# A change to a kernel

A Trainium2 kernel in raw Bass. Each change is traced through the code before it is run; then its result is given, and at the end why.

## The inputs

From the reference program:

~~~python
D_MODEL = 1024
BATCH = 1
SEQ = 1024
DEPTH = 1
DEC_BATCH = 8
DEC_SEQ = 4
PAST_LEN = 1024
PAGE_SIZE = 128
N_HEADS = 8
HEAD_DIM = 64
N_KV_HEADS = 2
GROUP = N_HEADS // N_KV_HEADS
NSA_WIDTH = N_HEADS * HEAD_DIM
KV_WIDTH = N_KV_HEADS * HEAD_DIM
CMP_LEN = 32
CMP_STRIDE = 16
CMP_HIDDEN = 128
SLC_BLK = 64
TOP_N = 16
WINDOW = 512
Q_BLOCK = 128
ROPE_THETA = 10000.0
ATTN_SCALE = HEAD_DIM ** -0.5
FORCE_BONUS = 1e4
NEG_INF = -1e30
GMLP_WIDTH = 512
GMLP_GROUPS = 8
GMLP_GROUP_DIM = GMLP_WIDTH // GMLP_GROUPS
GMLP_CHUNK = 128
N_MEM = 256
CROSS_HEADS = 4
CROSS_HEAD_DIM = D_MODEL // CROSS_HEADS
CROSS_SCALE = CROSS_HEAD_DIM ** -0.5
D_FF = -(-8 * D_MODEL // (3 * 256)) * 256
NORM_EPS = 1e-6
IN_SIZES = (NSA_WIDTH, KV_WIDTH, KV_WIDTH, KV_WIDTH, KV_WIDTH, KV_WIDTH, KV_WIDTH, N_HEADS * 3,
            GMLP_WIDTH, GMLP_WIDTH, D_MODEL, D_MODEL)
IN_WIDTH = sum(IN_SIZES)
IN_SPLITS = tuple(sum(IN_SIZES[:i + 1]) for i in range(len(IN_SIZES) - 1))
~~~

The reference program's inputs, by name, type and shape:

~~~text
x_prompt: float32 [1, 1024, 1024]
x_sample: float32 [8, 4, 1024]
mem_prompt: float32 [1, 256, 1024]
cache_cmp_k: float32 [1, 80, 128, 2, 64]
cache_cmp_v: float32 [1, 80, 128, 2, 64]
cache_slc_k: float32 [1, 80, 128, 2, 64]
cache_slc_v: float32 [1, 80, 128, 2, 64]
page_table: int32 [8, 8]
state_win_k: float32 [1, 8, 512, 2, 64]
state_win_v: float32 [1, 8, 512, 2, 64]
cache_mem_k: float32 [1, 8, 256, 4, 256]
cache_mem_v: float32 [1, 8, 256, 4, 256]
g_mix: float32 [1, 1024]
w_in: float32 [1, 1024, 4376]
cmp_pe: float32 [1, 2, 32, 64]
cmp_w1: float32 [1, 2, 32, 64, 128]
cmp_w2: float32 [1, 2, 128, 64]
gmlp_ln_g: float32 [1, 512]
gmlp_ln_b: float32 [1, 512]
gmlp_ws: float32 [1, 8, 128, 128]
gmlp_bs: float32 [1, 8, 128]
w_branch_a: float32 [1, 512, 1024]
w_branch_b: float32 [1, 512, 1024]
w_out: float32 [1, 1024, 1024]
g_cross: float32 [1, 1024]
g_mem: float32 [1, 1024]
w_cq: float32 [1, 1024, 1024]
w_ck: float32 [1, 1024, 1024]
w_cv: float32 [1, 1024, 1024]
w_co: float32 [1, 1024, 1024]
g_ffn: float32 [1, 1024]
w_gate: float32 [1, 1024, 2816]
w_up: float32 [1, 1024, 2816]
w_down: float32 [1, 2816, 1024]
g_final: float32 [1024]
~~~

## The kernel

This version passes the check below. Parts that the changes do not touch are left out, as marked.

~~~python
from contextlib import ExitStack, nullcontext
import numpy as np
import concourse.bass as bass
from concourse import mybir
ALU = mybir.AluOpType
ACT = mybir.ActivationFunctionType
F32 = mybir.dt.float32
F32R = mybir.dt.float32r
I32 = mybir.dt.int32
X = mybir.AxisListType.X
P = 128
D = 1024
KD = D // P
NP = 1024
NB = 8
NS = 4
TS = NB * NS
T = NP + TS
NT = NP // P
# ... lines 20 to 38 left out
def consts():
# ... lines 40 to 51 left out
    seen = (cend[None, None, :] <= (P * np.arange(NT)[None, :, None] + a[:, None, None])).astype(np.float32)
# ... lines 53 to 64 left out
    lane = np.zeros((TS, 8, TS), np.float32)
    for j in range(TS):
        for k in range(TS):
            if j // 4 == k // 4 and j % 4 <= k % 4:
                lane[j, :, k] = 1.0
    return {
# ... lines 71 to 74 left out
        "c_tril": (a[:, None] <= a[None, :]).astype(np.float32),
        "c_lane": lane,
# ... lines 77 to 90 left out
        self.eng, self.sem, self.n = eng, sem, 0
# ... lines 92 to 95 left out
class SplitStream:
    def __init__(self, sb, sem, ctx, name, depth, sets, rounds_on_act=False):
# ... lines 98 to 112 left out
    def round_tile(self, eng, it, step, m, depth):
        eng.wait_ge(self.w_in[m % 2], 16 * step * it + (16 * (m - m % 2) + 32))
        eng.wait_ge(self.done, 3 * step * it + (3 * m + 3))
        if self.rounds_on_act:
            eng.copy(self.w_hi[:, m % 2, 0:depth], self.raw[:, m % 2, 0:depth]).then_inc(self.rounded, 1)
# ... lines 118 to 139 left out
        last = first + tiles - 2
# ... lines 141 to 178 left out
def products(ps, hi, lo, depth=KD):
# ... lines 180 to 184 left out
def build(nc, i, o):
    with ExitStack() as top, nc.allow_non_contiguous_dma(reason="small tables"):
        taken = []
        def sem(name):
            taken.append(nc.alloc_semaphore(name))
            return taken[-1]
# ... lines 191 to 198 left out
        ident = sb(top, "ident", [P, P])
# ... lines 200 to 205 left out
        with ExitStack() as mid:
            qk = sb(mid, "qk", [P, 10, T])
            with ExitStack() as mix:
                hi, lo = halved(mix, "mix")
                uv = sb(mix, "uv", [P, 8, T])
                with ExitStack() as early:
                    gT = early.enter_context(nc.sbuf_tensor("gT", [24, T], F32, side="right"))
                    with ExitStack() as first:
                        xT = first.enter_context(nc.sbuf_tensor("x_first", [P, KD, T], F32, side="right"))
                        load_x(nc, i, sem, sb, banks, xT, ident, ones, gains)
                        project(nc, i, sem, sb, banks, xT, x_kept, hi, lo, qk, uv, gT, gains, G_MIX, ones)
                    vtok = sb(mix, "vtok", [P, NT, 2, P])
                    gates = sb(mix, "gates", [P, NT + 1, 24])
                    rope(nc, i, sem, sb, banks, qk)
                    rows_and_gmlp(nc, i, o, sem, sb, banks, gT, qk, uv, vtok, gates, ident)
                with ExitStack() as att:
                    ck = sb(att, "ck", [P, SRC, CMP])
                    cv = sb(att, "cv", [CMP, SRC, P])
                    compress(nc, i, o, sem, sb, banks, uv, ck, cv, ident)
                    oT = sb(att, "oT", [P, G, T])
                    attend_prompt(nc, i, sem, sb, banks, qk, vtok, gates, ck, cv, oT, ident)
                    attend_sample(nc, i, o, sem, sb, banks, qk, uv, gates, ck, cv, oT, ident)
# ... lines 228 to 235 left out
            with ExitStack() as mem:
                mkT = sb(mem, "mkT", [P, KD, NM])
                mv = sb(mem, "mv", [P, 2, D])
                memory(nc, i, o, sem, sb, banks, mkT, mv, ident, ones, gains, G_MEM)
                ring = sb(mem, "mem_ring", [P, MEM_SLOTS, 2, D])
                ring_in = [sem(f"mem_ring{s}") for s in range(MEM_SLOTS)]
                cross_prompt(nc, i, sem, sb, banks, cqT, qk, mkT, mv, ident, ring, ring_in)
                cross_sample(nc, i, sem, sb, banks, cqT, qk, ident, ring, ring_in)
# ... lines 244 to 249 left out
        finish(nc, i, o, sem, sb, banks, xT, ident)
def load_x(nc, i, sem, sb, banks, xT, ident, ones, gains):
    with ExitStack() as ctx:
# ... lines 253 to 258 left out
        with nc.Block() as block:
            @block.sync
            def _(sp):
                sp.dma_start(ident[:], i["c_ident"]).then_inc(const_in, 16)
                sp.dma_start(xin[0:TS, 2, :], i["x_sample"].rearrange("b s d -> (b s) d")).then_inc(x_in[2], 16)
                with sp.Fori(0, NT // 2) as it:
# ... lines 265 to 270 left out
            def turn(pe, h, s, rows, src):
                for k in range(4):
                    last = pe.transpose(tp[2 * h + s][:, k * P:k * P + rows], src[:, (4 * h + k) * P:(4 * h + k + 1) * P],
                                        ident[0:rows, 0:rows])
                last.then_inc(turned[h], 1)
            @block.tensor
            def _(pe):
# ... lines 278 to 280 left out
                with pe.Fori(0, NT // 2) as it:
# ... lines 282 to 287 left out
                for h in range(2):
                    pe.wait_ge(taken[h], NT + 1)
                    turn(pe, h, 0, TS, xin[0:TS, 2, :])
            def take(eng, h, copy):
                eng.sem_inc(taken[h], 2)
                with eng.Fori(0, NT // 2) as it:
                    for s in range(2):
                        eng.wait_ge(turned[h], 2 * it + s + 3)
                        copy(xT[:, 4 * h:4 * h + 4, bass.ds((2 * it + s) * P, P)],
                             tp[2 * h + s][:].rearrange("p (k c) -> p k c", k=4)).then_inc(taken[h], 1)
                eng.wait_ge(turned[h], NT + 3)
                copy(xT[:, 4 * h:4 * h + 4, NP:T],
                     tp[2 * h][:].rearrange("p (k c) -> p k c", k=4)[:, :, 0:TS]).then_inc(taken[h], 1)
            @block.scalar
            def _(act):
                for n, name in enumerate(("g_mix", "g_cross", "g_mem", "g_ffn")):
                    act.dma_start(gains[:, n, :], i[name][0].rearrange("(k p) -> p k", p=P)).then_inc(const_in, 16)
                take(act, 0, act.copy)
# ... lines 306 to 308 left out
def norm(nc, name, sem, sb, banks, src, dst, width, chunks, gains, g, ones):
    n = width // chunks
    with ExitStack() as ctx:
# ... lines 312 to 314 left out
        ps = banks(ctx, chunks)
        squared, summed, spread, rooted, chain = (sem(f"{name}_{x}") for x in ("squared", "summed", "spread", "rooted", "chain"))
        with nc.Block() as block:
# ... lines 318 to 332 left out
            def _(dve):
# ... lines 334 to 337 left out
                for c in range(chunks):
                    dve.wait_ge(spread, c + 1)
                    ch(dve.tensor_scalar(std[:, c], ps[c][:, 0:n], 1.0 / D, EPS, ALU.mult, ALU.add))
                for c in range(chunks):
                    dve.wait_ge(rooted, c + 1)
                    ch(dve.reciprocal(part[:, c], std[:, c]))
                    for k in range(KD):
                        dve.scalar_tensor_tensor(dst[:, k, c * n:(c + 1) * n], src[:, k, c * n:(c + 1) * n], gains[:, g, k:k + 1],
                                                 part[:, c], ALU.mult, ALU.mult)
class SplitNorm:
    SCRATCH = (KD + CH + 4) * C
    def __init__(self, sem, name, src, hi, lo, gain, ones, ps, scratch):
        self.src, self.hi, self.lo, self.gain, self.ones, self.ps = src, hi, lo, gain, ones, ps
# ... lines 351 to 355 left out
    def scalar(self, act, between=None):
# ... lines 357 to 361 left out
        for c in range(CH):
# ... lines 363 to 370 left out
            for k in range(KD):
                u = KD * c + k
                act.wait_ge(self.scaled, u + 1)
                act.copy(self.hi[:, k, cols(c)], self.h[:, u % 4]).then_inc(self.rounded, 1)
# ... lines 375 to 384 left out
    def vector(self, dve):
# ... lines 386 to 390 left out
        for c in range(CH):
            dve.wait_ge(self.spread, c + 1)
            ch(dve.tensor_scalar(self.part[:, c], self.ps[c][:, 0:C], 1.0 / D, EPS, ALU.mult, ALU.add))
# ... lines 394 to 399 left out
            for k in range(KD):
# ... lines 401 to 403 left out
                dve.scalar_tensor_tensor(self.h[:, u % 4], self.src[:, k, cols(c)], self.gain[:, k:k + 1],
                                         self.part[:, c], ALU.mult, ALU.mult).then_inc(self.scaled, 1)
def project(nc, i, sem, sb, banks, xT, x_kept, hi, lo, qk, uv, gT, gains, g, ones):
    w = i["w_in"][0].rearrange("(k p) n -> p k n", p=P)
    KV, UV, GN = G, G + 6, G + 6 + 8
    with ExitStack() as ctx:
        ps = banks(ctx, 6)
# ... lines 411 to 415 left out
        with nc.Block() as block:
# ... lines 417 to 438 left out
            def _(act):
# ... lines 440 to 444 left out
                st.take_tile(act, 0, 0, GN, lambda n, b, c: act.copy(gT[:, cols(c)], ps[b][0:24, 0:C]))
# ... lines 446 to 449 left out
def rope(nc, i, sem, sb, banks, qk):
    with ExitStack() as ctx:
# ... lines 452 to 455 left out
        ps = banks(ctx, 2)
# ... lines 457 to 459 left out
        with nc.Block() as block:
            @block.sync
            def _(sp):
                for dst, name in ((cos, "c_cos"), (sin, "c_sin"), (rot, "c_rot")):
                    sp.dma_start(dst[:], i[name]).then_inc(table_in, 16)
            @block.tensor
            def _(pe):
                pe.wait_ge(table_in, 48)
                for u, (tile, c) in enumerate(units):
                    if u >= 2:
                        pe.wait_ge(sin_done, u - 1)
                    pe.matmul(ps[u % 2][:, 0:C], rot[:], qk[:, tile, cols(c)], start=True, stop=True).then_inc(rotated, 1)
            @block.gpsimd
            def _(pool):
                pool.wait_ge(table_in, 48)
                for u, (tile, c) in enumerate(units):
                    if u >= 2:
                        pool.wait_ge(done, u - 1)
                    pool.tensor_tensor(t[:, u % 2, 1], qk[:, tile, cols(c)], cos[:, cols(c)], ALU.mult).then_inc(cos_done, 1)
            @block.vector
            def _(dve):
                dve.wait_ge(table_in, 48)
                for u, (tile, c) in enumerate(units):
                    dve.wait_ge(rotated, u + 1)
                    dve.tensor_tensor(t[:, u % 2, 0], ps[u % 2][:, 0:C], sin[:, cols(c)], ALU.mult).then_inc(sin_done, 1)
                    dve.wait_ge(sin_done, u + 1)
                    dve.wait_ge(cos_done, u + 1)
                    dve.tensor_tensor(qk[:, tile, cols(c)], t[:, u % 2, 0], t[:, u % 2, 1], ALU.add).then_inc(done, 1)
                for g in range(4):
                    dve.wait_ge(done, 3 * g + 3)
                    dve.tensor_scalar(qk[:, g, :], qk[:, g, :], HD ** -0.5, None, ALU.mult)
def rows_and_gmlp(nc, i, o, sem, sb, banks, gT, qk, uv, vtok, gates, ident):
    with ExitStack() as ctx:
        ws = sb(ctx, "ws", [P, 8, P])
        wsT = sb(ctx, "wsT", [P, 8, P])
        wlane = sb(ctx, "wlane", [TS, 8, TS])
        tril = sb(ctx, "tril", [P, P])
        lane = sb(ctx, "lane", [TS, 8, TS])
        bias = sb(ctx, "bias", [P, 4, P])
        ln_g = sb(ctx, "ln_g", [P, 512])
        ln_b = sb(ctx, "ln_b", [P, 512])
        kv = sb(ctx, "kv", [P, 2, 6, P])
        gv = sb(ctx, "gv", [TS, 512])
        vn = sb(ctx, "vn", [P, 2, 512])
        sp_t = sb(ctx, "sp_t", [P, 2, 4, P])
        stat = sb(ctx, "stat", [P, 2, 6])
        mom = sb(ctx, "mom", [P, 2, 2])
        dev = sb(ctx, "dev", [P, 2, 2])
        ps = banks(ctx, 8)
        loaded, lane0, lane_in, ws_turned, ws_kept = sem("gm_loaded"), sem("lane0"), sem("lane_in"), sem("ws_turned"), sem("ws_kept")
        a_full, b_full, v_full, s_full = (sem(f"rw_{x}_full") for x in "abvs")
        copied, v_kept, v_rooted, var_ready, chain, vn_ready, s_used = (
# ... lines 512 to 518 stand in the diff
            stored[t % 2] += 6 if t >= 4 else 4
            after.append(stored[t % 2])
        def rows(t):
            return P if t < NT else TS
        def at(t):
            return slice(t * P, t * P + rows(t))
# ... lines 525 to 531 stand in the diff
                for a in range(2):
                    sp.dma_start(bias[HD * a:HD * a + HD], bs[a].partition_broadcast(HD)).then_inc(loaded, 16)
                sp.dma_start(ln_g[:], i["gmlp_ln_g"][0].partition_broadcast(P)).then_inc(loaded, 16)
                sp.dma_start(ln_b[:], i["gmlp_ln_b"][0].partition_broadcast(P)).then_inc(loaded, 16)
                sp.wait_ge(lane0, 1)
                for b in range(NB):
                    for g in range(8):
                        sp.dma_start(wlane[NS * b:NS * b + NS, g, NS * b:NS * b + NS],
                                     i["gmlp_ws"][0, g, 0:NS, 0:NS].rearrange("i j -> j i")).then_inc(lane_in, 16)
            @block.gpsimd
            def _(pool):
                pool.memset(wlane[:], 0.0).then_inc(lane0, 1)
                for name, state in (("new_win_k_s", "state_win_k"), ("new_win_v_s", "state_win_v")):
                    pool.dma_start(o[name][0, :, 0:WIN - NS].rearrange("b t h d -> b (t h d)"),
                                   i[state][0, :, NS:WIN].rearrange("b t h d -> b (t h d)")).then_inc(win_out, 16)
                for t in range(NT + 1):
                    pool.wait_ge(copied, 2 * t + 2)
                    s = t % 2
                    flat = "t h d -> t (h d)"
                    for n, name in enumerate(("cmp_k", "cmp_v", "slc_k", "slc_v", "win_k", "win_v")):
                        if t < NT:
                            if n >= 4 and t < 4:
                                continue
                            dst = o[f"new_{name}_p"][0, 0].rearrange(flat)
                            r0 = t * P - (WIN if n >= 4 else 0)
                            dst = dst[r0:r0 + P]
                        elif n < 4:
                            dst = o[f"new_{name}_s"][0].rearrange("b s h d -> (b s) (h d)")
                        else:
                            dst = o[f"new_{name}_s"][0, :, WIN - NS:WIN].rearrange("b s h d -> b s (h d)")
                        pool.dma_start(dst, kv[0:rows(t), s, n]).then_inc(kv_out[s], 16)
                pool.wait_ge(gv_copied, 1)
                pool.dma_start(o["new_gmlp_v_s"][0].rearrange("b s c -> (b s) c"), gv[:]).then_inc(gv_out, 16)
                pool.wait_ge(gv_out, 16)
                pool.wait_ge(win_out, 32)
                for s in range(2):
# ... lines 568 to 578 stand in the diff
                        pe.wait_ge(v_kept, t - 1)
                        pe.wait_ge(gates_done, t - 1)
                    r = rows(t)
                    a, b, v = ps[t % 2], ps[2 + t % 2], ps[4 + t % 2]
                    for n in range(4):
                        last = pe.transpose(a[0:r, n * P:(n + 1) * P], qk[:, 4 + n, at(t)], ident[:])
                    last.then_inc(a_full, 1)
                    for n in range(2):
                        pe.transpose(b[0:r, n * P:(n + 1) * P], qk[:, 8 + n, at(t)], ident[:])
                    pe.transpose(b[0:r, 256:280], gT[:, at(t)], ident[0:24, 0:24]).then_inc(b_full, 1)
                    for n in range(4):
# ... lines 590 to 595 stand in the diff
                    pe.wait_ge(vn_ready, t + 1)
                    pe.wait_ge(ws_kept, 2)
                    if t >= 2:
                        pe.wait_ge(s_used, t - 1)
                    if t == NT:
                        pe.wait_ge(lane_in, 16 * 64)
                        pe.wait_ge(ws_kept, 3)
                    r = rows(t)
                    for g in range(8):
                        w = wsT[:, g, :] if t < NT else wlane[:, g, :]
                        a = HD * (g % 2)
                        last = pe.matmul(ps[6 + t % 2][a:a + HD, (g // 2) * P:(g // 2) * P + r], vn[0:r, t % 2, g * HD:(g + 1) * HD], w,
                                         start=True, stop=True, skip_group_check=True)
                    last.then_inc(s_full, 1)
            @block.scalar
            def _(act):
                for t in range(NT + 1):
                    r, s = rows(t), t % 2
                    if t >= 2:
                        act.wait_ge(kv_out[s], 16 * after[t - 2])
                    act.wait_ge(a_full, t + 1)
                    act.copy(kv[0:r, s, 0:4].rearrange("p a c -> p (a c)"), ps[s][0:r, :]).then_inc(copied, 1)
                    act.wait_ge(b_full, t + 1)
                    act.copy(kv[0:r, s, 4:6].rearrange("p a c -> p (a c)"), ps[2 + s][0:r, 0:256]).then_inc(copied, 1)
                    act.activation(gates[0:r, t, :], ps[2 + s][0:r, 256:280], ACT.Sigmoid).then_inc(gates_done, 1)
                    act.wait_ge(var_ready, t + 1)
                    act.sqrt(dev[0:r, s, 0:1], dev[0:r, s, 0:1]).then_inc(v_rooted, 1)
            @block.vector
            def _(dve):
                ch = Chain(dve, chain)
                for h in range(2):
                    dve.wait_ge(ws_turned, h + 1)
                    dve.tensor_tensor(wsT[:, 4 * h:4 * h + 4, :], ps[6 + h][:].rearrange("p (g c) -> p g c", g=4),
                                      tril[:].unsqueeze(1).to_broadcast([P, 4, P]), ALU.mult).then_inc(ws_kept, 1)
                dve.wait_ge(lane_in, 16 * 64)
                dve.tensor_tensor(wlane[:], wlane[:], lane[:], ALU.mult).then_inc(ws_kept, 1)
                def layer_norm(t):
                    r, s = rows(t), t % 2
                    v = ps[4 + s][0:r, :]
                    dve.wait_ge(v_full, t + 1)
                    ch(dve.bn_stats(stat[0:r, s], v))
                    ch(dve.bn_aggr(mom[0:r, s], stat[0:r, s]))
                    dve.tensor_scalar(dev[0:r, s, 0:1], mom[0:r, s, 1:2], EPS, None, ALU.add).then_inc(var_ready, 1)
                    if t < NT:
                        dve.wait_ge(copied, 2 * t + 2)
                        dve.tensor_copy(vtok[:, t], kv[:, s, 3:6:2])
                    else:
                        dve.tensor_copy(gv[:], v).then_inc(gv_copied, 1)
                    dve.wait_ge(v_rooted, t + 1)
                    ch(dve.reciprocal(dev[0:r, s, 1:2], dev[0:r, s, 0:1]))
                    if t >= 2:
                        dve.wait_ge(s_full, t - 1)
                    dve.tensor_scalar(vn[0:r, s], v, mom[0:r, s, 0:1], dev[0:r, s, 1:2], ALU.subtract, ALU.mult).then_inc(v_kept, 1)
                    dve.wait_ge(v_kept, t + 1)
                    ch(dve.tensor_tensor(vn[0:r, s], vn[0:r, s], ln_g[0:r], ALU.mult))
                    dve.tensor_tensor(vn[0:r, s], vn[0:r, s], ln_b[0:r], ALU.add).then_inc(vn_ready, 1)
                def spatial(t):
                    r, s = rows(t), t % 2
                    dve.wait_ge(s_full, t + 1)
                    y = ps[6 + s][:].rearrange("p (a c) -> p a c", a=4)
                    if t < NT:
                        dve.tensor_tensor(sp_t[:, s], y, bias[:], ALU.add).then_inc(s_used, 1)
                    else:
                        dve.tensor_tensor(sp_t[:, s, :, 0:TS].rearrange("p a (b i) -> p a b i", b=NB),
                                          y[:, :, 0:TS].rearrange("p a (b i) -> p a b i", b=NB),
# ... lines 661 to 667 stand in the diff
                        layer_norm(t + 1)
                    spatial(t)
def compress(nc, i, o, sem, sb, banks, uv, ck, cv, ident):
    with ExitStack() as ctx:
        w1 = uv[:, 4:8, :].rearrange("p a t -> p (a t)")[:, 0:2 * 16 * P].rearrange("p (k j f) -> p k j f", k=2, j=16)
        w2 = sb(ctx, "w2", [P, 2, HD])
        pe_in = sb(ctx, "pe_in", [P, 2, 16])
        pe_sum = sb(ctx, "pe_sum", [P, 2])
        table = sb(ctx, "table", [1, NB * PAGES], I32)
        page = sb(ctx, "page", [P, 2, 4, 2 * P])
        pairs = sb(ctx, "pairs", [P, 2, SRC, PAIRS])
        hid = sb(ctx, "hid", [P, 2, SRC * CMP])
        ps = banks(ctx, 8)
        loaded, table_in, chain = sem("cmp_loaded"), sem("cmp_table"), sem("cmp_chain")
        page_in = [[[sem(f"page_in{k}{s}{q}") for q in range(2)] for s in range(2)] for k in range(2)]
        turned = [sem(f"pair_turned{k}") for k in range(2)]
        kept = [[sem(f"pair_kept{k}{h}") for h in range(2)] for k in range(2)]
        summed, bias_sum, bias_kept, gelu_done, out_done = (sem(f"cmp_{x}") for x in ("summed", "bsum", "bias", "gelu", "out"))
        rest_kept = sem("cmp_rest")
        halves = [(0, 5), (5, SRC)]
        pools = ("cache_cmp_k", "cache_cmp_v")
        def gather(eng, q):
            eng.wait_ge(table_in, 16)
            for k in range(2):
                rows = i[pools[k]][0].rearrange("g (p a) h d -> g p (a h d)", a=2)
                with eng.Fori(0, NB // 2) as it:
                    for s in range(2):
                        eng.wait_ge(turned[k], 4 * it + 2 * s + 2)
                        if k == 1:
                            eng.wait_ge(turned[0], 4 + 2 * SRC)
                        for j in range(q, PAGES, 2):
                            at = eng.value_load(table[0:1, bass.ds((2 * it + s) * PAGES + j, 1)], min_val=0, max_val=N_POOL - 1)
                            eng.dma_start(page[HD * q:HD * q + HD, s, j // 2],
                                          rows[bass.ds(at, 1)].rearrange("g p c -> (g p) c")).then_inc(page_in[k][s][q], 16)
                if q == 0:
                    eng.wait_ge(turned[k], 2 * NB + 2)
                    own = o[("new_cmp_k_p", "new_cmp_v_p")[k]][0, 0].rearrange("(j p a) h d -> p j (a h d)", a=2, p=P)
                    eng.dma_start(page[:, 0], own).then_inc(page_in[k][0][0], 16)
        with nc.Block() as block:
            @block.sync
            def _(sp):
                sp.dma_start(table[:], i["page_table"].rearrange("(o b) j -> o (b j)", o=1)).then_inc(table_in, 16)
                for k in range(2):
                    sp.dma_start(w1[:, k], i["cmp_w1"][0, k].rearrange("(j a) d f -> (a d) j f", a=2)).then_inc(loaded, 16)
                    sp.dma_start(pe_in[:, k], i["cmp_pe"][0, k].rearrange("(j a) d -> (a d) j", a=2)).then_inc(loaded, 16)
                sp.dma_start(w2[:], i["cmp_w2"][0].rearrange("k f d -> f k d")).then_inc(loaded, 16)
                gather(sp, 0)
            @block.gpsimd
            def _(pool):
                gather(pool, 1)
            @block.tensor
            def _(pe):
                def turn(k, s):
                    for a in range(2):
                        for j in range(4):
                            last = pe.transpose(ps[2 * a + s][:, j * P:(j + 1) * P], page[:, s, j, P * a:P * a + P], ident[:])
                        last.then_inc(turned[k], 1)
                for k in range(2):
# ... lines 726 to 739 left out
                    if k == 0:
                        pe.wait_ge(loaded, 16 * 5)
# ... lines 742 to 769 left out
            def keep(eng, h, copy):
                for k in range(2):
                    eng.sem_inc(kept[k][h], 2)
                    with eng.Fori(0, NB // 2) as it:
                        for s in range(2):
                            eng.wait_ge(turned[k], 4 * it + 2 * s + h + 5)
                            for hh in range(2):
                                last = copy(pairs[HD * h:HD * h + HD, hh, bass.ds(2 * it + s, 1), :].rearrange("p a t -> p (a t)"),
# ... lines 778 to 780 left out
                    for hh in range(2):
                        last = copy(pairs[HD * h:HD * h + HD, hh, NB, :], ps[2 * h][HD * hh:HD * hh + HD, :])
# ... lines 783 to 800 left out
            def _(act):
                keep(act, 0, act.copy)
# ... lines 803 to 809 left out
def attend_prompt(nc, i, sem, sb, banks, qk, vtok, gates, ck, cv, oT, ident):
    BOTH = 2 * CMP
    with ExitStack() as ctx:
        diag = sb(ctx, "diag", [P, P])
        far = sb(ctx, "far", [P, P])
        seen = sb(ctx, "seen", [P, NT, CMP])
        hidden = sb(ctx, "hidden", [P, NT, CMP])
# ... lines 817 to 828 left out
        ps = banks(ctx, 4)
        wide = [ctx.enter_context(nc.psum_tensor(f"scores{k}", [P, 1024], F32)) for k in range(2)]
        loaded, cleared, both_ready, cv_in = sem("mask_in"), sem("at_cleared"), sem("at_ck_both"), sem("at_cv_both")
# ... lines 832 to 834 left out
        units = [(t, None, None, "cmp") if n < 0 else (t, n // 4, n // 2 % 2, ("sel", "win")[n % 2])
                 for t in range(NT) for n in range(-1, 16)]
# ... lines 837 to 849 left out
        with nc.Block() as block:
            @block.sync
            def _(sp):
                for dst, name in ((diag, "c_diag"), (far, "c_far"), (seen, "c_seen"), (hidden, "c_hidden")):
                    sp.dma_start(dst[:], i[name]).then_inc(loaded, 16)
# ... lines 855 to 858 left out
            def _(pool):
# ... lines 860 to 864 left out
                for u, (t, g, h, kind) in enumerate(units):
# ... lines 866 to 871 left out
                    pool.tensor_scalar(scale[:, u % 2], ident[:], factor[:, u % 4:u % 4 + 1], gates[:, t, j:j + 1], ALU.mult, ALU.mult).then_inc(scaled, 1)
            @block.tensor
            def _(pe):
# ... lines 875 to 892 left out
                def turn(u):
# ... lines 894 to 898 left out
                    for n, b0, b1 in group_list(u):
                        if n >= 2:
                            pe.wait_ge(pt_free[n % 2], n // 2)
                        for b in range(b0, b1):
                            at = slice((b - b0) * P, (b - b0 + 1) * P)
                            if kind == "cmp":
                                last = pe.transpose(ps[n % 2][0:BOTH, at], probs[:, u % 2, b * BOTH:(b + 1) * BOTH], ident[:])
# ... lines 906 to 913 left out
                    if kind == "sel" and h == 0:
                        if t or g >= 2:
                            pe.wait_ge(out_kept, G * t + g - 1)
                        if g == 0:
                            n = first_group[17 * t]
                            pe.wait_ge(pt_free[n % 2], n // 2 + 1)
                        pe.matmul(out[:, 0:P], cv_both[:], c_turned[:, t % 2, g], start=True, stop=False, skip_group_check=True)
                    k0 = 0 if kind == "sel" else max(t - 4, 0)
                    for n, b0, b1 in group_list(u):
                        pe.wait_ge(pt_free[n % 2], n // 2 + 1)
                        for b in range(b0, b1):
                            last = pe.matmul(out[HD * h:HD * h + HD, 0:P], vtok[:, k0 + b, int(kind == "win"), HD * h:HD * h + HD], turned[:, u % 2, b],
                                             start=False, stop=last_of_group(u) and b == blocks(u) - 1, tile_position=(0, HD * h),
                                             skip_group_check=True)
                    last.then_inc(pv, 1)
                pe.wait_ge(loaded, 64)
                pe.wait_ge(both_ready, 2)
                scores(0)
                pe.wait_ge(cv_in, 32)
                for u in range(len(units)):
                    if u + 1 < len(units):
                        scores(u + 1)
                    turn(u)
                    if u > 0:
                        values(u - 1)
                values(len(units) - 1)
            def empty(eng, copy, which, u):
                for n, b0, b1 in group_list(u):
                    if n % 2 == which:
                        eng.wait_ge(pt, n + 1)
                        if u >= 3:
                            eng.wait_ge(pv, heads_done(u - 2))
                        if units[u][3] == "cmp":
                            dst, r = c_turned[:, units[u][0] % 2], BOTH
                        else:
                            dst, r = turned[:, u % 2, b0:b1, :], P
                        copy(dst.rearrange("p b c -> p (b c)"), ps[n % 2][0:r, 0:(b1 - b0) * P]).then_inc(pt_free[which], 1)
            @block.scalar
            def _(act):
                def exp(u):
                    act.wait_ge(peak, u + 1)
                    if u >= 2:
                        act.wait_ge(pt, first_group[u - 1])
                    if units[u][3] == "cmp":
                        act.activation(probs[:, u % 2, 0:8 * CMP], cs[:].rearrange("p h n -> p (h n)"), ACT.Exp).then_inc(expd, 1)
                    else:
                        n = blocks(u) * P
                        act.activation(probs[:, u % 2, 0:n], wide[u % 2][:, 0:n], ACT.Exp, bias=mx[:, u % 4:u % 4 + 1],
                                       accum_out=total[:, u % 4:u % 4 + 1]).then_inc(expd, 1)
                def keep(u):
                    t, g, _, _ = units[u]
                    act.wait_ge(pv, heads_done(u))
# ... lines 966 to 974 stand in the diff
            @block.vector
            def _(dve):
                ch = Chain(dve, chain)
                def peaks(u):
                    t, _, _, kind = units[u]
                    s = wide[u % 2]
                    dve.wait_ge(score, u + 1)
                    if kind == "cmp":
                        ch(dve.tensor_tensor(cs[:], s[:, 0:8 * CMP].rearrange("p (h n) -> p h n", h=8),
                                             hidden[:, t].unsqueeze(1).to_broadcast([P, 8, CMP]), ALU.add))
                        ch(dve.tensor_reduce(cmx[:], cs[:], X, ALU.max))
                        dve.tensor_tensor(cs[:], cs[:], cmx[:].unsqueeze(2).to_broadcast([P, 8, CMP]), ALU.subtract).then_inc(peak, 1)
                        return
                    n = blocks(u) * P
                    ch(dve.tensor_tensor(s[:, n - P:n], s[:, n - P:n], diag[:], ALU.add))
                    if kind == "win" and t >= 4:
                        ch(dve.tensor_tensor(s[:, 0:P], s[:, 0:P], far[:], ALU.add))
                    dve.tensor_reduce(mx[:, u % 4:u % 4 + 1], s[:, 0:n], X, ALU.max, negate=True).then_inc(peak, 1)
                def show(u):
                    t = units[u][0]
                    p = probs[:, u % 2, 0:8 * CMP].rearrange("p (h n) -> p h n", h=8)
                    dve.wait_ge(expd, u + 1)
                    ch(dve.tensor_tensor(p, p, seen[:, t].unsqueeze(1).to_broadcast([P, 8, CMP]), ALU.mult))
                    ch(dve.tensor_reduce(ctotal[:], p, X, ALU.add))
                    ch(dve.tensor_scalar(ctotal[:], ctotal[:], 1e-30, None, ALU.max))
                    ch(dve.reciprocal(ctotal[:], ctotal[:]))
                    gate = gates[:, t, :].rearrange("p (h g j) -> p g h j", h=2, g=4)[:, :, :, 0]
                    ch(dve.tensor_tensor(ctotal[:].rearrange("p (g h) -> p g h", g=4), ctotal[:].rearrange("p (g h) -> p g h", g=4), gate, ALU.mult))
                    dve.tensor_tensor(p, p, ctotal[:].unsqueeze(2).to_broadcast([P, 8, CMP]), ALU.mult).then_inc(shown, 1)
                dve.wait_ge(loaded, 64)
                peaks(0)
                for u in range(len(units)):
                    if units[u][3] == "cmp":
                        show(u)
                    else:
                        dve.wait_ge(expd, u + 1)
                        dve.reciprocal(factor[:, u % 4:u % 4 + 1], total[:, u % 4:u % 4 + 1]).then_inc(divided, 1)
                    if u + 1 < len(units):
                        peaks(u + 1)
                    empty(dve, dve.tensor_copy, 0, u)
def attend_sample(nc, i, o, sem, sb, banks, qk, uv, gates, ck, cv, oT, ident):
    SEL, WINC = 0, 1532
    CMPC, ROWG, SC0, SC1 = 0, 64, 96, 112
    PS_, PW, PC = 0, 1028, 1544
    with ExitStack() as ctx:
        ring = uv[:, 4:8, :].rearrange("p a t -> p (a t)")[:, 0:2 * 12 * P].rearrange("p (s j c) -> p s j c", s=2, j=12)
        probs = qk[:, 4:6, :].rearrange("p a t -> p (a t)")
        table = sb(ctx, "table_s", [1, NB * PAGES], I32)
        kT = sb(ctx, "kT", [P, 2, 12 * P])
        pT = sb(ctx, "pT", [P, 16, P])
        q_rows = sb(ctx, "q_rows", [P, NB, 32])
# ... lines 1026 to 1038 left out
        loaded, table_in, zeroed, q_ready = sem("sa_loaded"), sem("sa_table"), sem("sa_zeroed"), sem("sa_q")
# ... lines 1040 to 1066 left out
        with nc.Block() as block:
            @block.sync
            def _(sp):
                sp.dma_start(table[:], i["page_table"].rearrange("(o b) j -> o (b j)", o=1)).then_inc(table_in, 16)
                for dst, name in ((same, "c_same"), (shared, "c_shared"), (new, "c_new"), (old, "c_old"), (row_of, "c_row_of"),
                                  (hg, "c_hg"), (block_no, "c_block")):
                    src = i[name].rearrange("p x j -> p (x j)") if name == "c_hg" else i[name]
                    sp.dma_start(dst[:], src).then_inc(loaded, 16)
                sp.dma_start(v_new[:, 0], o["new_slc_v_s"][0].rearrange("b s h d -> s b (h d)")).then_inc(loaded, 16)
                sp.dma_start(v_new[:, 1], o["new_win_v_s"][0, :, WIN - NS:WIN].rearrange("b s h d -> s b (h d)")).then_inc(loaded, 16)
# ... lines 1077 to 1085 left out
            def _(pe):
                pe.wait_ge(loaded, 16 * 9)
# ... lines 1088 to 1091 left out
                def turn_keys(b):
# ... lines 1093 to 1095 left out
                    for j in range(3):
                        n = per * grp + 3 * bb + j
                        room(n)
                        for m in range(4):
                            last = pe.transpose(tp[n % 2][:, m * P:(m + 1) * P], ring[:, load % 2, 4 * j + m, :], ident[:])
# ... lines 1101 to 1117 left out
                def group(n, blocks):
                    room(n)
                    for m, (at, w) in enumerate(blocks):
                        last = pe.transpose(tp[n % 2][0:w, m * P:(m + 1) * P], probs[:, at:at + w], ident[:])
                    last.then_inc(turned, 1)
                for grp in range(2):
                    b0, n0 = 4 * grp, per * grp
                    pe.matmul(misc[:, ROWG:ROWG + 24], row_of[:, grp], gates[0:TS, NT, :], start=True, stop=True,
# ... lines 1126 to 1131 left out
                    if grp == 1:
                        pe.matmul(misc[:, ROWG:ROWG + 24], row_of[:, grp], gates[0:TS, NT, :], start=True, stop=True,
# ... lines 1134 to 1158 left out
            def keep(eng, copy, which, grp, ns):
                for n in ns:
# ... lines 1161 to 1165 left out
                    if m < 12:
# ... lines 1167 to 1169 left out
                        copy(kT[:, b % 2, 512 * (m % 3):512 * (m % 3) + 512], src[:]).then_inc(kept[which], 1)
                    elif m == 12:
                        copy(pT[0:CMP, 15], src[0:CMP, 0:P]).then_inc(kept[which], 1)
                    elif m < 16:
                        copy(pT[:, 4 * (m - 13):4 * (m - 13) + 4, :].rearrange("p b c -> p (b c)"), src[:]).then_inc(kept[which], 1)
                    else:
                        copy(pT[0:NS, 12:14].rearrange("p b c -> p (b c)"), src[0:NS, 0:2 * P])
                        copy(pT[0:CMP, 14], src[0:CMP, 2 * P:3 * P]).then_inc(kept[which], 1)
            @block.scalar
            def _(act):
# ... lines 1180 to 1182 left out
                for grp in range(2):
                    n0 = per * grp
                    keep(act, act.copy, 1, grp, range(n0, n0 + 12))
                    act.wait_ge(ready, 3 * grp + 1)
                    exp(CMPC, PC, CMP, 0)
                    keep(act, act.copy, 1, grp, [n0 + 12])
# ... lines 1189 to 1191 left out
                    keep(act, act.copy, 1, grp, range(n0 + 13, n0 + 17))
            @block.vector
            def _(dve):
# ... lines 1195 to 1200 left out
                dve.wait_ge(loaded, 16 * 9)
                for grp in range(2):
# ... lines 1203 to 1207 left out
                    ch(dve.tensor_tensor(small[:, 0], misc[:, ROWG:ROWG + 24], hg[:], ALU.mult))
# ... lines 1209 to 1216 left out
                    dve.tensor_scalar(probs[:, PC:PC + CMP], probs[:, PC:PC + CMP], one[:, 10:11], None, ALU.mult).then_inc(cmp_p, 1)
# ... lines 1218 to 1224 left out
                    ch(dve.tensor_tensor(small[:, 5, 1:15], small[:, 5, 1:15], block_no[:, 1:15], ALU.mult))
                    ch(dve.tensor_reduce(one[:, 4:5], small[:, 5, 1:15], X, ALU.max))
                    ch(dve.tensor_scalar(small[:, 6, 0:16], block_no[:], one[:, 4:5], NEG, ALU.is_equal, ALU.mult))
# ... lines 1228 to 1230 left out
                    dve.tensor_scalar(probs[:, PC:PC + CMP], probs[:, PC:PC + CMP], small[:, 1, 0:1], None, ALU.mult)
                    dve.wait_ge(expd, 3 * grp + 3)
                    ch(dve.reciprocal(one[:, 10:12], one[:, 6:8]))
                    dve.tensor_scalar(probs[:, 0:PW], probs[:, 0:PW], one[:, 10:11], small[:, 1, 1:2], ALU.mult, ALU.mult)
                    dve.tensor_scalar(probs[:, PW:PC], probs[:, PW:PC], one[:, 11:12], small[:, 1, 2:3], ALU.mult, ALU.mult).then_inc(probs_ready, 1)
# ... lines 1236 to 1241 left out
def merge(nc, i, sem, sb, banks, hi, lo, oT, uv, qk):
# ... lines 1243 to 1245 left out
    with ExitStack() as ctx:
# ... lines 1247 to 1249 left out
        ps = banks(ctx, 7)
        st = SplitStream(sb, sem, ctx, "mg", KD, 3)
        ab_in = [sem(f"ab_w{s}") for s in range(2)]
        ab_done, ab_freed, sg_used, chain, waited = (sem(x) for x in ("ab_done", "ab_freed", "sg_used", "mg_chain", "ab_waited"))
        with nc.Block() as block:
# ... lines 1255 to 1297 left out
            def _(dve):
# ... lines 1299 to 1301 left out
                with dve.Fori(0, 4) as it:
                    for j in range(6):
# ... lines 1304 to 1307 left out
                        for m in range(2):
                            dve.tensor_tensor(prod[:, b, m], sg[:, r, m, c], ps[3 + 2 * b + m][:, 0:C], ALU.mult).then_inc(chain, 1)
# ... lines 1310 to 1313 left out
def add_product(nc, name, sem, sb, banks, w, src, hi, lo, xT, x_kept=None):
    w = w.rearrange("(k p) n -> p k n", p=P)
    with ExitStack() as ctx:
        ps = banks(ctx, 6)
        st = SplitStream(sb, sem, ctx, name, KD, 6, rounds_on_act=True)
        rounded, split, x_in = (sem(f"{name}_x_{x}") for x in ("rounded", "split", "in"))
        with nc.Block() as block:
# ... lines 1321 to 1336 left out
            def _(act):
                for c in range(CH):
                    act.copy(hi[:, :, cols(c)], src[:, 0:KD, cols(c)]).then_inc(rounded, 1)
# ... lines 1340 to 1354 left out
def normed_product(nc, name, sem, sb, banks, w, xT, scratch, hi, lo, dst, gains, g, ones):
    w = w.rearrange("(k p) n -> p k n", p=P)
    with ExitStack() as ctx:
        ps = banks(ctx, 6)
        st = SplitStream(sb, sem, ctx, name, KD, 6)
        norm_x = SplitNorm(sem, name, xT, hi, lo, gains[:, g], ones, ps, scratch)
        with nc.Block() as block:
# ... lines 1362 to 1377 left out
            def _(act):
                st.start_take(act)
                norm_x.scalar(act)
                st.take(act, 0, KD, lambda n, b, c: act.copy(flat(dst[:, bass.ds(n, 1), cols(c)]), ps[b][:, 0:C]))
# ... lines 1382 to 1384 left out
def feed_forward(nc, i, sem, sb, banks, hi, lo, xT, gains, g, ones):
# ... lines 1386 to 1388 left out
    with ExitStack() as ctx:
# ... lines 1390 to 1393 left out
        ps = banks(ctx, 6)
# ... lines 1395 to 1401 left out
        with nc.Block() as block:
# ... lines 1403 to 1440 left out
            def _(dve):
# ... lines 1442 to 1444 left out
                for up_at, down_at, f, size in plan:
                    with dve.Fori(0, size // 2) as it:
                        for j in range(6):
# ... lines 1448 to 1451 left out
                            dve.tensor_tensor(a, sg[:, j % 2], ps[2 * (j % 3) + 1][:, 0:C], ALU.mult).then_inc(chain, 1)
# ... lines 1453 to 1461 left out
def memory(nc, i, o, sem, sb, banks, mkT, mv, ident, ones, gains, g):
    with ExitStack() as outer:
        memT = sb(outer, "memT", [P, KD, NM])
        hmT = sb(outer, "hmT", [P, KD, NM])
        with ExitStack() as ctx:
# ... lines 1467 to 1469 left out
            with nc.Block() as block:
# ... lines 1471 to 1474 left out
                def _(pe):
                    pe.wait_ge(mem_in, 16)
                    for m in range(2):
                        for h in range(2):
                            for k in range(4):
                                last = pe.transpose(tp[2 * m + h][:, k * P:(k + 1) * P], rows[:, m, (4 * h + k) * P:(4 * h + k + 1) * P], ident[:])
# ... lines 1481 to 1488 left out
        with ExitStack() as ctx:
# ... lines 1490 to 1494 left out
            with nc.Block() as block:
# ... lines 1496 to 1507 left out
                def _(pe):
# ... lines 1509 to 1517 left out
                    for m in range(2):
                        for h in range(2):
# ... lines 1520 to 1522 left out
                            for k in range(4):
                                last = pe.transpose(ps[2 + u % 2][:, k * P:(k + 1) * P], mkT[:, 4 * h + k, m * P:(m + 1) * P], ident[:])
# ... lines 1525 to 1534 left out
                def _(act):
                    for n in range(8):
                        act.wait_ge(done, n + 1)
                        act.copy(mkT[:, n, :], ps[n % 2][:, 0:NM]).then_inc(kept, 1)
# ... lines 1539 to 1553 left out
def cross_prompt(nc, i, sem, sb, banks, cqT, qk, mkT, mv, ident, ring, ring_in):
    units = [(t, h) for t in range(NT) for h in range(4)]
    N = len(units)
    with ExitStack() as ctx:
# ... lines 1558 to 1561 left out
        ps = banks(ctx, 7)
        score, peak, expd, divided, scaled, pt, pt_kept, pv, out_kept, chain = (
            sem(f"cp_{x}") for x in ("score", "peak", "exp", "divided", "scaled", "pt", "pt_kept", "pv", "out", "chain"))
        with nc.Block() as block:
# ... lines 1566 to 1605 left out
            def _(pool):
                for u in range(N):
# ... lines 1608 to 1610 left out
                    pool.tensor_scalar(scale[:, u % 2], ident[:], one_over[:, u % 4:u % 4 + 1], None, ALU.mult).then_inc(scaled, 1)
            @block.scalar
            def _(act):
# ... lines 1614 to 1620 left out
                for u in range(N):
# ... lines 1622 to 1626 left out
                    act.copy(turned[:, u % 2], ps[3 + u % 2][:, 0:NM]).then_inc(pt_kept, 1)
            @block.vector
            def _(dve):
                ch = Chain(dve, chain)
                def peaks(u):
                    dve.wait_ge(score, u + 1)
                    ch(dve.tensor_reduce(top_[:, u % 4:u % 4 + 1], ps[u % 3][:, 0:NM], X, ALU.max, negate=True))
                    dve.tensor_scalar(mx[:, u % 4:u % 4 + 1], top_[:, u % 4:u % 4 + 1], CSCALE, None, ALU.mult).then_inc(peak, 1)
# ... lines 1635 to 1649 left out
def cross_sample(nc, i, sem, sb, banks, uv, qk, ident, ring, ring_in):
    with ExitStack() as ctx:
# ... lines 1652 to 1662 left out
        with nc.Block() as block:
# ... lines 1664 to 1676 left out
            def _(pe):
                pe.wait_ge(q_ready, KD)
                def turn_keys(b):
                    n = 8 * (b // 4) + b % 4
                    pe.wait_ge(ring_in[n % MEM_SLOTS], 16 * (n // MEM_SLOTS + 1))
                    for x in range(4):
                        if b > 0:
                            pe.wait_ge(kept[x % 2], 2 * b - 1 + x // 2)
                        for k in range(2):
                            for m in range(2):
                                last = pe.transpose(tp[x][:, k * NM + m * P:k * NM + (m + 1) * P],
                                                    ring[:, n % MEM_SLOTS, m, (2 * x + k) * P:(2 * x + k + 1) * P], ident[:])
                        last.then_inc(keys, 1)
                turn_keys(0)
                for grp in range(2):
# ... lines 1692 to 1704 left out
                    for m in range(2):
                        last = pe.transpose(probs_tp[:, m * P:(m + 1) * P], probs[:, grp, m * P:(m + 1) * P], ident[:])
# ... lines 1707 to 1719 left out
            def keep(eng, copy, which):
                for b in range(NB):
                    for x in (which, which + 2):
# ... lines 1723 to 1725 left out
                        copy(kT[:, b % 2, 2 * x:2 * x + 2, :].rearrange("p k c -> p (k c)"), tp[x][:]).then_inc(kept[which], 1)
# ... lines 1727 to 1729 left out
            def _(act):
                for grp in keep(act, act.copy, 1):
# ... lines 1732 to 1735 left out
            def _(dve):
# ... lines 1737 to 1741 left out
                for grp in keep(dve, dve.tensor_copy, 0):
                    dve.wait_ge(score, 4 * grp + 4)
                    ch(dve.tensor_reduce(one[:, grp, 2:3], sc[grp][:, 0:NM], X, ALU.max, negate=True))
                    dve.tensor_scalar(one[:, grp, 0:1], one[:, grp, 2:3], CSCALE, None, ALU.mult).then_inc(peak, 1)
                    dve.wait_ge(expd, grp + 1)
                    ch(dve.reciprocal(one[:, grp, 3:4], one[:, grp, 1:2]))
                    dve.tensor_scalar(probs[:, grp], probs[:, grp], one[:, grp, 3:4], None, ALU.mult).then_inc(normed, 1)
# ... lines 1749 to 1752 left out
def finish(nc, i, o, sem, sb, banks, xT, ident):
    with ExitStack() as ctx:
# ... lines 1755 to 1764 left out
        def n_rows(t):
            return P if t < NT else TS
        with nc.Block() as block:
            @block.tensor
            def _(pe):
                for t in range(NT + 1):
                    if t >= 4:
                        pe.wait_ge(scaled, t - 3)
                    for k in range(KD):
                        last = pe.transpose(tp[t % 4][0:n_rows(t), k * P:(k + 1) * P], xT[:, k, t * P:t * P + n_rows(t)], ident[:])
                    last.then_inc(turned, 1)
            @block.vector
            def _(dve):
                ch = Chain(dve, chain)
                def mean_square(t):
# ... lines 1780 to 1785 left out
                    ch(dve.tensor_tensor(mom[0:r, s, 2:3], mom[0:r, s, 0:1], mom[0:r, s, 0:1], ALU.mult))
                    dve.scalar_tensor_tensor(rms[0:r, t % 4, 0:1], mom[0:r, s, 1:2], EPS, mom[0:r, s, 2:3], ALU.add, ALU.add).then_inc(meant, 1)
                mean_square(0)
                for t in range(NT + 1):
                    if t < NT:
# ... lines 1791 to 1795 left out
            def _(act):
# ... lines 1797 to 1801 left out
                for t in range(NT + 1):
                    if t < NT:
# ... lines 1804 to 1810 left out
            def _(pool):
                pool.wait_ge(gain_in, 16)
                for t in range(NT + 1):
# ... lines 1814 to 1817 left out
                    pool.tensor_tensor(y[0:r, t % 3], rows[0:r, t % 3], gain[0:r], ALU.mult).then_inc(done, 1)
            @block.sync
            def _(sp):
                sp.dma_start(gain[:], i["g_final"].partition_broadcast(P)).then_inc(gain_in, 16)
                for t in range(NT + 1):
                    sp.wait_ge(done, t + 1)
                    dst = o["y_prompt"][0, t * P:(t + 1) * P] if t < NT else o["y_sample"].rearrange("b s c -> (b s) c")
# ... lines 1825 to 1848 left out
~~~

## The check

Each version is built for the chip and then run in the instruction-level simulator with its race detector on. The run must end, and the outputs must be finite and agree with the reference within bounds. A version can fail by a data race, a semaphore race, a deadlock, NaN or inf, wrong values, a read of memory that it has not written, or a refusal by the build. The simulator fills memory that was never written with NaN and refuses most reads of bytes that still belong to an earlier tile.

## Change 1, to the kernel above

~~~diff
--- before.py
+++ after.py
@@ -512,7 +512,7 @@
             sem(f"rw_{x}") for x in ("copied", "v_kept", "rooted", "var", "chain", "vn", "s_used"))
         gates_done, gv_copied, gv_out = sem("gates_done"), sem("gv_copied"), sem("gv_out")
         kv_out = [sem(f"kv_out{s}") for s in range(2)]
-        win_out = sem("win_out")
+        win_out, ws_in = sem("win_out"), sem("gm_ws_in")
         stored = [0, 0]
         after = []
         for t in range(NT + 1):
@@ -525,7 +525,7 @@
         with nc.Block() as block:
             @block.sync
             def _(sp):
-                sp.dma_start(ws[:], i["gmlp_ws"][0].rearrange("g i j -> i g j")).then_inc(loaded, 16)
+                sp.dma_start(ws[:], i["gmlp_ws"][0].rearrange("g i j -> i g j")).then_inc(ws_in, 16)
                 sp.dma_start(tril[:], i["c_tril"]).then_inc(loaded, 16)
                 sp.dma_start(lane[:], i["c_lane"]).then_inc(loaded, 16)
                 bs = i["gmlp_bs"][0].rearrange("(t a) i -> a t i", a=2)
@@ -568,11 +568,6 @@
                     pool.wait_ge(kv_out[s], 16 * stored[s])
             @block.tensor
             def _(pe):
-                pe.wait_ge(loaded, 16 * 7)
-                for h in range(2):
-                    for g in range(4):
-                        last = pe.transpose(ps[6 + h][:, g * P:(g + 1) * P], ws[:, 4 * h + g, :], ident[:])
-                    last.then_inc(ws_turned, 1)
                 def turn(t):
                     if t >= 2:
                         pe.wait_ge(copied, 2 * t - 2)
@@ -590,6 +585,11 @@
                         last = pe.transpose(v[0:r, n * P:(n + 1) * P], uv[:, 4 + n, at(t)], ident[:])
                     last.then_inc(v_full, 1)
                 turn(0)
+                pe.wait_ge(ws_in, 16)
+                for h in range(2):
+                    for g in range(4):
+                        last = pe.transpose(ps[6 + h][:, g * P:(g + 1) * P], ws[:, 4 * h + g, :], ident[:])
+                    last.then_inc(ws_turned, 1)
                 for t in range(NT + 1):
                     if t < NT:
                         turn(t + 1)
@@ -661,7 +661,7 @@
                                           bias[:, :, 0:NS].unsqueeze(2).to_broadcast([P, 4, NB, NS]), ALU.add).then_inc(s_used, 1)
                     dve.wait_ge(s_used, t + 1)
                     dve.tensor_tensor(uv[:, 0:4, at(t)], sp_t[:, s, :, 0:r], uv[:, 0:4, at(t)], ALU.mult)
-                dve.wait_ge(loaded, 16 * 7)
+                dve.wait_ge(loaded, 16 * 6)
                 layer_norm(0)
                 for t in range(NT + 1):
                     if t < NT:
@@ -966,9 +966,9 @@
                     act.copy(oT[:, g, t * P:(t + 1) * P], ps[2 + g % 2][:, 0:P]).then_inc(out_kept, 1)
                 exp(0)
                 for u in range(len(units)):
-                    empty(act, act.copy, 1, u)
                     if u + 1 < len(units):
                         exp(u + 1)
+                    empty(act, act.copy, 1, u)
                     if u > 0 and last_of_group(u - 1):
                         keep(u - 1)
                 keep(len(units) - 1)
~~~

### Trace

1. The hunks in order:
   - A new semaphore `ws_in` ("gm_ws_in") is added in `rows_and_gmlp`.
   - The `ws` load increments `ws_in` instead of `loaded`.
   - The PE prelude is removed: `wait_ge(loaded, 16 * 7)`, eight transposes of `ws` into `ps[6]`/`ps[7]`, and `ws_turned`.
   - The same transposes return after `turn(0)`, behind `wait_ge(ws_in, 16)`.
   - The DVE wait before `layer_norm(0)` goes from 7 loads to 6.
   - In `attend_prompt`, ACT issues `exp(u + 1)` before `empty(act, act.copy, 1, u)`.

2. Do the counts match? SP increments `loaded` for `tril`, `lane`, two `bias` halves, `ln_g` and `ln_b`. That is 6 loads, or 96 = 16 * 6. `ws_in` has a single DMA, and only its full 16 means that all data has landed. Both constants are right.

3. Are the moved transposes safe on PE? `turn(0)` writes `ps[0]`, `ps[2]` and `ps[4]`, and for t = 0 it skips the `t >= 2` waits. The transposes write `ps[6]` and `ps[7]`, which are different banks. `ws` is read after `ws_in` 16, and `ident` was loaded in an earlier block. Spatial matmuls into `ps[6]` still follow `pe.wait_ge(ws_kept, 2)`. Nothing is reordered harmfully here.

4. Can the move deadlock? DVE first waits on `ws_turned` 1. PE reaches that after `turn(0)`, which waits on nothing from DVE. ACT at t = 0 copies after `a_full` 1 and `b_full` 1, then waits on `var_ready`, which DVE gives in `layer_norm(0)`. No cycle forms.

5. What went with the removed `pe.wait_ge(loaded, 16 * 7)`? It covered all seven loads, so `ws_turned` carried "`tril` and `lane` have landed" to every waiter. The readers on DVE stand at the head of its program:
   - `dve.wait_ge(ws_turned, h + 1)`, then `dve.tensor_tensor(wsT..., ps[6 + h]..., tril[:]...)`.
   - `dve.wait_ge(lane_in, 16 * 64)`, then `dve.tensor_tensor(wlane[:], wlane[:], lane[:], ALU.mult)`.

   The only DVE wait on `loaded` is the changed line `dve.wait_ge(loaded, 16 * 6)`, which is printed after both, just before `layer_norm(0)`.

6. Is the `tril` read ordered some other way? For h = 0 the chain is the `ws` DMA, `ws_in` = 16, four PE transposes, `ws_turned` = 1, then the DVE read of `tril`. The `tril` DMA increments only `loaded`, which nothing on that chain waits for. Both DMAs are issued from SP, `ws` first. The Trainium skill's DMA page says that completion is not FIFO per issuing engine and that only the completion semaphore orders a reader. Even queue order would be the wrong way round, as `tril` is issued after `ws`. The write of `tril` and its DVE read are therefore unordered.

7. Is `lane` in the same position? Its load also increments only `loaded`. DVE reads it after `lane_in` = 1024, which comes from 64 later SP DMAs into `wlane`. Their completion does not show that all of `lane` has landed, so this is a second unordered pair, though a comfortable one in time. `bias`, `ln_g` and `ln_b` are read inside `layer_norm` and `spatial`, after the 96 wait, so those are covered.

8. Can the `attend_prompt` swap deadlock? `exp(u + 1)` waits for `peak` u + 2. DVE issues `peaks(u + 1)` before its own `empty` of u, and PE issues `scores(u + 1)` before `turn(u)`. At u = 1, `exp(2)` needs `scores(2)`, which follows `turn(0)` on PE, and ACT already did `empty(0)`. In a middle trip, `scores(u + 1)` follows `values(u - 2)`, and that needs only earlier emptying. At the last u there is no `exp`. The body of `scores` is left out, so its own waits are not judged.

9. Does the swap overwrite `probs`? `exp(u + 1)` writes slot (u + 1) % 2, last read by `turn(u - 1)`. `act.wait_ge(pt, first_group[u])` covers every group of u - 1. `mx` and `total` have four slots, and `peak` follows DVE's earlier reciprocals. The PSUM copies keep their `pt` waits, so that order holds.

10. The fault is the lost ordering of `tril`, and then of `lane`, against DVE. It lies in the static order and not in timing, so the race detector should report the `tril` read first. A schedule where `tril` is still unwritten would have the read refused instead, but `ws` is eight times larger than `tril`, so an early landing with a reported race is likelier. The forecast is a data race on `tril`.

Verdict before the run: it fails with a data race (chance of passing: 4 in 100).

### Result

The version failed with a data race.

~~~text
RaceCondition: Single-core race (core 0)
READ(tril) without proper synchronization with prior op WRITE(tril) that updates gm_loaded to 16, but this READ only waited on gm_loaded >= 0. The prior op is SDMA packets on HWDGE queue of SP (qSPDynamicHW) engines 0,1,2,3,4,5,6,7,8,9,10,11,12,13,14,15 (#52 on engine 0).
Prior Instruction I-1365 :  SP DMACopy out=[dt.float32@tril_set:[[128, 128], [1, 128]]] in=[dt.float32@c_tril_set:[[128, 128], [1, 128]]] queue=qSPDynamicHW mode=Copy oob_is_err=True cce_op=AluOpType.bypass single_packet=False ant_dge_precooked=True  update:S[gm_loaded]+=16
Current Instruction I-1807 : DVE TensorTensor wait:S[ws_turned]>=1 out=[dt.float32@wsT_set:[[1024, 128], [1, 512]]] in=[dt.float32@bank6_1359_set:[[512, 128], [1, 512]], dt.float32@tril_set:[[128, 128], [0, 4], [1, 128]]] op=AluOpType.mult  update:S[ws_kept]++1
~~~

## Trying a fix

Steps 5 to 7 found it: I-1807, the DVE read of `tril`, waited on `ws_turned` >= 1 but on `gm_loaded` >= 0, against I-1365. The repair must put all six loads before both mask products; moving the 96 wait to DVE's head covers `tril` and `lane`.

~~~diff
--- before.py
+++ after.py
@@ -624,4 +624,5 @@
             def _(dve):
                 ch = Chain(dve, chain)
+                dve.wait_ge(loaded, 16 * 6)
                 for h in range(2):
                     dve.wait_ge(ws_turned, h + 1)
@@ -662,5 +663,4 @@
                     dve.wait_ge(s_used, t + 1)
                     dve.tensor_tensor(uv[:, 0:4, at(t)], sp_t[:, s, :, 0:r], uv[:, 0:4, at(t)], ALU.mult)
-                dve.wait_ge(loaded, 16 * 6)
                 layer_norm(0)
                 for t in range(NT + 1):
~~~

The count 96 is the full sum of the six loads, so both masks have landed before DVE reads them, and `bias`, `ln_g` and `ln_b` stay covered. SP issues these loads without waiting for DVE, so no cycle forms, and PE keeps its separate `ws_in` wait. No space is added. The remaining risk is the `attend_prompt` swap, which the first race hid and whose `scores` waits are left out; the printed waits likely hold. Chance of passing: 92 in 100.

The patched version passed the check.

The run confirms that the 96 wait at DVE's head orders the `tril` and `lane` reads; the patched version was not run on a chip. The patch cures the fault. "The repair must put all six loads before both mask products" was too strict: only `tril` and `lane` have to land before their readers, and a semaphore that counts only those two loads, waited for in full, would also do. On the shared `loaded`, only the full 96 shows that both have landed. With this patch the mask products also wait for the `bias`, `ln_g` and `ln_b` loads, while PE's early `turn(0)` stays. The forecast's "likely hold" was a guess at the left-out `scores`; no run tested the `attend_prompt` swap alone.

## Why change 1 failed

The deciding rule is from the Trainium skill's DMA page: completion is not FIFO per issuing engine, and data has landed only at the semaphore's full count. Before the change, `pe.wait_ge(loaded, 16 * 7)` stood ahead of the transposes, so `ws_turned` implied that all seven loads had landed. A chip could multiply by stale `tril` bytes and give wrong `wsT`; this was not run.

The trace in hindsight. The forecast was right. Steps 5 and 6 decided it, and they hold: step 5 found both DVE readers ahead of the only `loaded` wait, and step 6 followed `tril` to the reported pair. Step 8's "needs only earlier emptying" is too narrow: for a "sel" unit with `h == 0`, `values` can also wait at `pe.wait_ge(out_kept, G * t + g - 1)`, which a `keep` that ACT issued in an earlier trip meets, so its conclusion stands. The message does not name the second unordered pair, `lane` in step 7; the patched version orders it too, by the 96 wait ahead of both multiplies. Step 8 left the body of `scores` unjudged; the swapped `exp` and `empty` remain in the patched version, which settles that doubt for the simulator. Step 7's "a comfortable one in time" and step 10's talk of early landing were guesses about timing.

To carry over. When a load is split onto a new semaphore, or a wait on a shared load count is narrowed or moved, list every buffer that count covered and check that each reader, on any engine, is still ordered after its own load's full count, by a wait of its own or through a chain of later semaphores.
